# A change to a kernel

A Trainium2 kernel in Tile. Each change is traced through the code before it is run; then its result is given, and at the end why.

## The inputs

From the reference program:

~~~python
D_MODEL = 1024
BATCH = 1
SEQ = 256
DEPTH = 1
HEAD_DIM = 64
GRID_W = 64
NA_HEADS = 8
NA_WIN_ROWS = 8
NA_WIN_COLS = 16
NA_QCOL_BLOCK = 16
NA_KCOL_BLOCK = NA_QCOL_BLOCK + NA_WIN_COLS
DIL_CONFIGS = ((128, 1), (512, 4), (2048, 16))
DIL_HEADS_PER_GROUP = 4
DIL_N_GROUPS = len(DIL_CONFIGS)
DIL_QBLOCK = 64
ROT_DIM = HEAD_DIM // 4
ROPE_THETA = 500000.0
NA_WIDTH = NA_HEADS * HEAD_DIM
DIL_WIDTH = DIL_N_GROUPS * DIL_HEADS_PER_GROUP * HEAD_DIM
DIL_OUT_WIDTH = DIL_HEADS_PER_GROUP * HEAD_DIM
IN_WIDTH = 3 * NA_WIDTH + 3 * DIL_WIDTH + 2 * D_MODEL
PEER_HEADS = 8
PEER_NKEYS = 128
PEER_NEXPERTS = PEER_NKEYS * PEER_NKEYS
PEER_QDIM = 256
PEER_TOPK = 16
PEER_CHUNK = 256
PLE_DIM = 256
RMS_EPS = 1e-6
CHUNK = 64
Q_BLOCK = 128
MIX_WIDTH = D_MODEL
POOL_WIDTH = MIX_WIDTH // 2
POOL_WINDOWS = (2, 4, 8, 16)
POOL_GROUPS = len(POOL_WINDOWS)
POOL_GROUP_DIM = POOL_WIDTH // POOL_GROUPS
ATTN_WIDTH = MIX_WIDTH - POOL_WIDTH
DIFF_HEAD_DIM = 64
D_FF = 2816
EPS = 1e-6
def setup_inputs(seed=0):
    out = dict(first_inputs(seed))
    for name, value in second_inputs(seed + 1).items():
        if name != "x":
            out[name + "_2"] = value
    return out
def setup_inputs(seed=0):
    import zlib
    import numpy as np
    out = dict(_drawn_inputs(seed))
    spreads = {}
    factors = {'qk_norm_na': 3.072,
     'qk_norm_dil': 3.832,
     'norm_ple': 5.058,
     'lambda_q1_2': 2.919,
     'conv_b_2': 5.147,
     'pool_scale_2': 2.752,
     'attn_norm_g_2': 3.005,
     'norm_ffn_g_2': 3.534}
    for name, (base, spread) in spreads.items():
        noise = np.random.default_rng([zlib.crc32(name.encode()), seed]).standard_normal(out[name].shape)
        drawn = base * np.exp(spread * noise) if base else spread * noise
        out[name] = jnp.asarray(drawn.astype(out[name].dtype))
    for name, factor in factors.items():
        out[name] = (out[name] * factor).astype(out[name].dtype)
    return out
~~~

## The kernel

This version passes the check below. Parts that the changes do not touch are left out, as marked.

~~~python
from contextlib import ExitStack, contextmanager, nullcontext
import numpy as np
import concourse.bass as bass
import concourse.tile as tile
from concourse import mybir
from concourse._compat import with_exitstack
F32 = mybir.dt.float32
F32R = mybir.dt.float32r
F16 = mybir.dt.float16
BF = mybir.dt.bfloat16
I32 = mybir.dt.int32
U32 = mybir.dt.uint32
AF = mybir.ActivationFunctionType
OP = mybir.AluOpType
AX = mybir.AxisListType
PSUM = bass.MemoryType.PSUM
P = 128
S = 256
D = 1024
KD = D // P
EPS = 1e-6
NEG = -1.0e30
NKEY = 128
TOPK = 16
NROUTE = 48
NFIRST = 112
TAIL = 2
GGATE = 0
QSTEP = 2
USTEP = 1
STEPS = (2, 2, 2)
WIDTH = (2, 3)
MIX_ORDER = (4, 5, 6, 0, 1, 2, 3, 7)
GSCALE = 16384.0
NPAIR = 22
G_MIX, G_FFN, G_PLE, G_MIX2, G_FFN2 = 0, 8, 16, 24, 32
QK_NA, QK_DIL, P_SCALE, A_GAIN, CONV_W, CONV_B = 40, 42, 44, 48, 52, 184
N_SMALL = 228
C_ID, C_BONE, C_INVF = 0, 128, 256
N_CONST = 257
ROW = [TOPK // (r + 1) for r in range(TOPK)]
OFF = [sum(ROW[:r]) for r in range(TOPK)]
NCAND = sum(ROW)
class HL:
    def __init__(self, hi, lo):
        self.hi, self.lo = hi, lo
    def __getitem__(self, i):
        return HL(self.hi[i], self.lo[i])
class Stream:
    def __init__(self, ctx, tc, nc, units, raw_bufs=4, part_bufs=3):
        self.tc, self.nc, self.units = tc, nc, units
        self.raw_bufs, self.ahead = raw_bufs, part_bufs - 1
        self.raw_pool = ctx.enter_context(tc.tile_pool(name="wraw", bufs=raw_bufs))
        self.part_pool = ctx.enter_context(tc.tile_pool(name="wpart", bufs=part_bufs))
        self.raw, self.part = {}, {}
        self.loaded = self.split_to = self.used = 0
    def load(self, n):
        while self.loaded < min(n, len(self.units)):
            src = self.units[self.loaded]
            w = src.shape[1]
            r = self.raw_pool.tile([P, 1024], F32, name="wr", tag="wr")
            self.nc.sync.dma_start(r[:, :w], src)
            self.raw[self.loaded] = (r, w)
            self.loaded += 1
    def split(self, n):
        while self.split_to < min(n, len(self.units)):
            i = self.split_to
            self.load(i + 1)
            r, w = self.raw.pop(i)
            hi = self.part_pool.tile([P, 1024], F32R, name="wh", tag="wh")
            lo = self.part_pool.tile([P, 1024], F32R, name="wl", tag="wl")
            self.last = [self.nc.scalar.activation(hi[:, :w], r[:, :w], AF.Copy).ins,
                         self.nc.vector.tensor_tensor(lo[:, :w], r[:, :w], hi[:, :w].bitcast(F32), op=OP.subtract).ins]
            self.part[i] = HL(hi, lo)
            self.split_to += 1
            self.load(self.split_to + self.raw_bufs)
    @contextmanager
    def first(self):
        with self.tc.issue_after(self.last[0]), self.tc.issue_after(self.last[1]):
            yield
    def get(self, ahead=None):
        i = self.used
        self.split(i + 1 + (self.ahead if ahead is None else ahead))
        self.used += 1
        return self.part.pop(i)
class Background:
    def __init__(self, stream):
        self.stream = stream
        self.jobs = []
        self.width = 1
    def add(self, gen):
        self.jobs.append(gen)
    def step(self, n=1):
        for _ in range(n):
            done = []
            for job in self.jobs[:self.width]:
                try:
                    with self.stream.first():
                        next(job)
                except StopIteration:
                    done.append(job)
            self.jobs = [j for j in self.jobs if j not in done]
    def drain(self):
        while self.jobs:
            self.step()
def run(gen):
    for _ in gen:
        pass
@with_exitstack
def block_kernel(ctx, tc, nc, a, out, dbg=None):
    TT, TS, STT, ACT = nc.vector.tensor_tensor, nc.vector.tensor_scalar, nc.vector.scalar_tensor_tensor, nc.scalar.activation
    MM = nc.tensor.matmul
    def debug(name, ap):
        if dbg is not None and name in dbg:
            nc.sync.dma_start(dbg[name], ap)
    cst = ctx.enter_context(tc.tile_pool(name="cst", bufs=1))
    keep = ctx.enter_context(tc.tile_pool(name="keep", bufs=1))
    pmm = ctx.enter_context(tc.tile_pool(name="pmm", bufs=2, space=PSUM))
    ptr = ctx.enter_context(tc.tile_pool(name="ptr", bufs=2, space=PSUM))
    nc.scalar.preload_act_table_set("natural_log_exp_and_others")
    x = keep.tile([P, 2, D], F32, name="x")
    ident = cst.tile([P, P], F32, name="ident")
    nc.scalar.dma_start(ident, a["con"][:, :P])
    for n in range(2):
        for t in range(2):
            c = slice(n * 512, (n + 1) * 512)
            nc.sync.dma_start(x[:, t, c], a["x"][t][:, c])
    small = cst.tile([P, N_SMALL], F32, name="small")
    nc.scalar.dma_start(small, a["small"])
    eps = cst.tile([P, 1], F32, name="eps")
    nc.vector.memset(eps, EPS)
    ones = cst.tile([P, P], F32, name="ones")
    nc.vector.memset(ones, 1.0)
    mhalf = cst.tile([P, 2], F32, name="mhalf")
    nc.vector.memset(mhalf, -0.5)
    identb = cst.tile([P, P], BF, name="identb")
    nc.vector.tensor_copy(identb, ident)
    order = []
    order += [a["w_v"][i] for i in range(10)]
    order += [a["w_q"][i] for i in range(20)]
    order += [a["w_g"][i] for i in range(16)]
    order += [a["w_br"][0]]
    for i in range(KD):
        if i + 1 < KD:
            order.append(a["w_br"][i + 1])
        if i < KD - TAIL:
            order.append(a["w_out"][i])
    order += [a["w_out"][i] for i in range(KD - TAIL, KD)]
    order += [a["w_query"][i] for i in range(16)]
    order += [a["u"][i] for i in range(NKEY)]
    order += [a["v"][i] for i in range(NKEY)]
    order += [a["w_ple"][i] for i in range(2)]
    order += [a["w_ple_gate"][i] for i in range(KD)]
    order += [a["w2_vp"][i] for i in range(4)]
    order += [a["w2_qk"][i] for i in range(8)]
    order += [a["w2_vp"][4 + i] for i in range(4)]
    order += [a["w_o"][k] for k in MIX_ORDER]
    for g in range(NPAIR):
        order += [a["w_up"][g], a["w_up"][NPAIR + g]]
        if 0 < g < NPAIR - TAIL + 1:
            order.append(a["w_down"][g - 1])
    order += [a["w_down"][g] for g in range(NPAIR - TAIL, NPAIR)]
    st = Stream(ctx, tc, nc, order, raw_bufs=4, part_bufs=3)
    st.load(4)
    bg = Background(st)
    hT = HL(keep.tile([P, KD, S], F32R, name="h_hi"), keep.tile([P, KD, S], F32R, name="h_lo"))
    def mm3(o, l, r, start, stop):
        MM(o, lhsT=l.hi, rhs=r.hi, start=start, stop=False)
        MM(o, lhsT=l.hi, rhs=r.lo, start=False, stop=False)
        MM(o, lhsT=l.lo, rhs=r.hi, start=False, stop=stop)
    def split(dst, src):
        ins = ACT(dst.hi, src, AF.Copy)
        TT(dst.lo, src, dst.hi.bitcast(F32), op=OP.subtract)
        return ins
    def even_odd(ap):
        return ap.rearrange("p (t n) -> p n t", t=2)
    def in_order(ap):
        return ap.rearrange("p (n t) -> p n t", t=2)
    def rms_rstd(pool):
        ss = pool.tile([P, 2, 2], F32, name="ss")
        rstd = pool.tile([P, 2], F32, name="rstd")
        junk = pool.tile([P, 512], F32, name="junk", bufs=1)
        for n in range(2):
            for t in range(2):
                ACT(junk, x[:, t, n * 512:(n + 1) * 512], AF.Square, scale=1.0 / 32, accum_out=ss[:, n, t:t + 1])
        STT(ss[:, 0, :], ss[:, 0, :], EPS, ss[:, 1, :], op0=OP.add, op1=OP.add)
        nc.gpsimd.tensor_tensor(rstd, ss[:, 0, :], mhalf, op=OP.pow)
        return rstd
    class Norm:
        def __init__(self, g0, ordered=False):
            self.g0, self.ordered, self.tiles = g0, ordered, {}
        def transposes(self, t, n):
            for k2 in (2 * n, 2 * n + 1):
                if k2 not in self.tiles:
                    self.tiles[k2] = ptr.tile([P, 2, S], F32, name="tr", tag="mm")
                for j in range(2):
                    k = 2 * k2 + j
                    nc.tensor.transpose(self.tiles[k2][:, j, t * P:(t + 1) * P], x[:, t, k * P:(k + 1) * P], ident)
        def evacuate(self, n):
            for k in range(4 * n, 4 * n + 4):
                g = small[:, self.g0 + k:self.g0 + k + 1]
                src, dst = self.tiles[k // 2][:, k % 2, :], hT[:, k, :]
                if self.ordered:
                    src, dst = even_odd(src), HL(in_order(dst.hi), in_order(dst.lo))
                ACT(dst.hi, src, AF.Identity, scale=g)
                STT(dst.lo, src, g, dst.hi.bitcast(F32), op0=OP.mult, op1=OP.subtract)
        def rest(self):
            self.transposes(1, 1)
            self.evacuate(1)
    def token_row(pool, rstd, ordered=False):
        dg = pool.tile([P, 2, P], F32, name="dg", bufs=1)
        for t in range(2):
            TS(dg[:, t, :], ident, rstd[:, t:t + 1], None, op0=OP.mult)
        p = ptr.tile([P, S], F32, name="row", tag="mm")
        MM(p, lhsT=ones, rhs=dg, start=True, stop=True)
        row = pool.tile([P, S], F32, name="row", bufs=1)
        if ordered:
            ACT(in_order(row), even_odd(p), AF.Copy)
        else:
            ACT(row, p, AF.Copy)
        return row
    def rescale(pool, row, dst, bufs=2):
        for k in range(0, KD, 2):
            r = pool.tile([P, 2, S], F32, name="rsc", bufs=bufs)
            TT(r, hT.hi[:, k:k + 2, :].bitcast(F32), hT.lo[:, k:k + 2, :].bitcast(F32), op=OP.add)
            TT(r, r, row[:, None, :].to_broadcast([P, 2, S]), op=OP.mult)
            split(dst[:, k:k + 2, :], r)
    def feature_unit(o, w, rhs, half=None):
        for k in range(KD):
            if k == KD // 2 and half is not None:
                half()
            mm3(o, w[:, k * P:(k + 1) * P], rhs[:, k, :], k == 0, k == KD - 1)
    def new_acc():
        return [pacc.tile([P, 512], F32, name=f"acc{i}") for i in range(4)]
    def token_unit(acc, w, lhs, k, first, last):
        for t in range(2):
            for n in range(2):
                mm3(acc[2 * t + n], lhs[:, k, t * P:(t + 1) * P], w[:, n * 512:(n + 1) * 512], first, last)
    def finish(acc, lhs_k, add, norm=None):
        ws = [st.get(2 - i) for i in range(len(lhs_k))]
        quarters = [(t, n) for n in range(2) for t in range(2)]
        for b, (t, n) in enumerate(quarters):
            for i, w in enumerate(ws):
                l, k = lhs_k[i]
                mm3(acc[2 * t + n], l[:, k, t * P:(t + 1) * P], w[:, n * 512:(n + 1) * 512], False, i == len(ws) - 1)
            add(t, n)
            if norm is not None and b:
                norm.transposes(*quarters[b - 1])
                if b == 2:
                    norm.evacuate(0)
    def token_stage(acc, lhs, ks, add, norm, first=None):
        for i, k in enumerate(ks[:-TAIL]):
            token_unit(acc, st.get(0 if first and not i else None), lhs, k, i == 0, False)
            if first and not i:
                first()
        finish(acc, [(lhs, k) for k in ks[-TAIL:]], add, norm)
    def add_to_x(acc):
        def add(t, n):
            c = slice(n * 512, (n + 1) * 512)
            TT(x[:, t, c], x[:, t, c], acc[2 * t + n], op=OP.add)
        return add
    with ExitStack() as ph:
        big = ph.enter_context(tc.tile_pool(name="b1", bufs=1))
# ... lines 264 to 270 left out
        bones = big.tile([P, P], F32, name="bones")
        nc.sync.dma_start(bones, a["con"][:, C_BONE:C_BONE + P])
        rot = big.tile([P, 2, S], F32, name="rot")
        nc.sync.dma_start(rot, a["rot"])
        mask = big.tile([P, 2, 512], BF, name="mask")
        with tc.tile_pool(name="mraw", bufs=1) as nr:
            mraw = nr.tile([P, 1024], F32, name="mraw")
            nc.sync.dma_start(mraw, a["dil_mask"])
            nc.vector.tensor_copy(mask.rearrange("p a b -> p (a b)"), mraw)
        wk = ph.enter_context(tc.tile_pool(name="w1", bufs=2))
        qkd = big.tile([P, 2, 6, S], F32, name="qkd")
        qka = big.tile([P, 2, 4, S], F32, name="qka")
        vv = big.tile([P, 2, 1280], F32, name="vv")
        gates = big.tile([P, 16, S], F32, name="gates")
        o_na = HL(big.tile([P, 4, S], F32R, name="ona_h"), big.tile([P, 4, S], F32R, name="ona_l"))
        o_dil = HL(big.tile([P, 2, S], F32R, name="odil_h"), big.tile([P, 2, S], F32R, name="odil_l"))
        banks = ExitStack()
        psc = banks.enter_context(tc.tile_pool(name="psc", bufs=2, space=PSUM))
        def head_norm(raw, sq, dst, g0, rope):
            ss = ptr.tile([P, 2, S], F32, name="tr", tag="mm")
            MM(ss, lhsT=bones, rhs=sq, start=True, stop=True)
            yield
            rs = wk.tile([P, 2, S], F32, name="rs")
            ACT(rs, ss, AF.Ln, scale=1.0 / 64, bias=eps)
            ACT(rs, rs, AF.Exp, scale=-0.5)
            qn = wk.tile([P, 2, S], F32, name="qn") if rope else dst
# ... lines 297 to 299 left out
            if rope:
                r2 = wk.tile([P, 2, S], F32, name="r2")
                nc.vector.stream_shuffle(r2, qn, [i + 8 if i < 8 else i - 8 if i < 16 else i for i in range(32)])
                TT(qn, qn, rot[:, 0:1, :].to_broadcast([P, 2, S]), op=OP.mult)
                TT(r2, r2, rot[:, 1:2, :].to_broadcast([P, 2, S]), op=OP.mult)
                TT(dst, qn, r2, op=OP.add)
        def scores():
            return psc.tile([P, 1024], F32, name="sc")
        def dilated(j):
            po, cj = 64 * (j % 2), j // 2
            row = slice(po, po + 64)
            sc = scores()
            for qt in range(2):
                q = slice(qt * P, (qt + 1) * P)
                o = sc[:, qt * 512:(qt + 1) * 512]
                MM(o, lhsT=identb, rhs=mask[:, qt, :], start=True, stop=False)
                MM(o[:, :S], lhsT=qkd[row, 0, cj, q], rhs=qkd[row, 1, cj, :], start=False, stop=False)
                for g in (1, 2):
                    MM(o[:, (g + 1) * P:(g + 2) * P], lhsT=qkd[row, 0, 2 * g + cj, q], rhs=qkd[row, 1, 2 * g + cj, q], start=False, stop=g == 2)
            yield
            mx = wk.tile([P, 8], F32, name="mx")
            nc.vector.tensor_reduce(mx[:, 0:2], sc.rearrange("p (a b) -> p a b", a=2), axis=AX.X, op=OP.max)
            TS(mx[:, 2:4], mx[:, 0:2], -0.125, None, op0=OP.mult)
            pr = wk.tile([P, 2, 512], F32, name="pr", tag="pr")
            for qt in range(2):
                ACT(pr[:, qt, :], sc[:, qt * 512:(qt + 1) * 512], AF.Exp, scale=0.125, bias=mx[:, 2 + qt:3 + qt], accum_out=mx[:, 4 + qt:5 + qt])
            nc.vector.reciprocal(mx[:, 6:8], mx[:, 4:6])
            for qt in range(2):
                TS(pr[:, qt, :], pr[:, qt, :], mx[:, 6 + qt:7 + qt], None, op0=OP.mult)
            yield
            pT = wk.tile([P, 4, S], F32, name="pT", tag="pT")
            for qt in range(2):
                p = ptr.tile([P, 4, P], F32, name="tr", tag="mm")
                for i in range(4):
                    nc.tensor.transpose(p[:, i, :], pr[:, qt, i * P:(i + 1) * P], ident)
                yield
                ACT(pT[:, :, qt * P:(qt + 1) * P], p, AF.Copy)
            pv = ptr.tile([P, S], F32, name="pv", tag="mm")
            c = 512 + j * 64
            for kt in range(2):
                MM(pv[row, :], lhsT=vv[:, kt, c:c + 64], rhs=pT[:, kt, :], start=kt == 0, stop=False)
            for g in (1, 2):
                for t in range(2):
                    q = slice(t * P, (t + 1) * P)
                    MM(pv[row, q], lhsT=vv[:, t, c + g * S:c + g * S + 64], rhs=pT[:, g + 1, q], start=False, stop=g == 2 and t == 1)
            yield
            split(HL(o_dil.hi[row, cj, :], o_dil.lo[row, cj, :]), pv[row, :])
        def neighbourhood(hp):
            bias = wk.tile([P, 4, S], F32, name="pr", tag="pr")
            nc.sync.dma_start(bias, a["na_bias"][hp])
            yield
            sc = scores()
            for i in range(4):
                hh, qt = divmod(i, 2)
                po = 64 * hh
                MM(sc[:, i * S:(i + 1) * S], lhsT=qka[po:po + 64, 0, hp, qt * P:(qt + 1) * P],
                   rhs=qka[po:po + 64, 1, hp, :], start=True, stop=True)
            yield
            pr = bias.rearrange("p a b -> p (a b)")
            STT(pr, sc, 0.125, pr, op0=OP.mult, op1=OP.add)
            mx = wk.tile([P, 12], F32, name="mxn")
            nc.vector.tensor_reduce(mx[:, 0:4], pr.rearrange("p (a b) -> p a b", a=4), axis=AX.X, op=OP.max, negate=True)
            for i in range(4):
                ACT(pr[:, i * S:(i + 1) * S], pr[:, i * S:(i + 1) * S], AF.Exp, bias=mx[:, i:i + 1], accum_out=mx[:, 4 + i:5 + i])
            nc.vector.reciprocal(mx[:, 8:12], mx[:, 4:8])
            for i in range(4):
                TS(pr[:, i * S:(i + 1) * S], pr[:, i * S:(i + 1) * S], mx[:, 8 + i:9 + i], None, op0=OP.mult)
            yield
            pT = wk.tile([P, 2, 2, S], F32, name="pTn", tag="pT")
            for hh in range(2):
                for qt in range(2):
                    p = ptr.tile([P, 2, P], F32, name="trn", tag="mm")
                    for kt in range(2):
                        c = (2 * hh + qt) * S + kt * P
                        nc.tensor.transpose(p[:, kt, :], pr[:, c:c + P], ident)
                    yield
                    ACT(pT[:, hh, :, qt * P:(qt + 1) * P], p, AF.Copy)
            pv = ptr.tile([P, S], F32, name="pvn", tag="mm")
            for hh in range(2):
# ... lines 379 to 381 left out
            yield
            neighbourhood.last = split(o_na[:, hp, :], pv)
        hP = mT = HL(big.tile([P, KD, S], F32R, name="hp_h"), big.tile([P, KD, S], F32R, name="hp_l"))
        for i in range(5):
            ps = pmm.tile([P, 2, S], F32, name="mm", tag="mm")
# ... lines 387 to 403 left out
        def heads(raw, sq, dst, g0, rope, jobs):
            yield from head_norm(raw, sq, dst, g0, rope)
            for job in jobs:
                bg.add(job)
        bg.width = WIDTH[0]
        late = ()
        for i in range(10):
            ps = pmm.tile([P, 2, S], F32, name="mm", tag="mm")
# ... lines 412 to 416 left out
            raw = wk.tile([P, 2, S], F32, name="raw", bufs=3)
            ACT(raw, ps, AF.Copy)
            sq = wk.tile([P, 2, S], F32, name="sq", bufs=3)
# ... lines 420 to 426 left out
        for i in range(8):
            ps = pmm.tile([P, 2, S], F32, name="mm", tag="mm")
# ... lines 429 to 437 left out
        pacc = banks.enter_context(tc.tile_pool(name="pacc", bufs=1, space=PSUM))
# ... lines 439 to 441 left out
        def branch(c):
            w = st.get()
            ps = pmm.tile([P, 2, S], F32, name="mm", tag="mm")
            for k in range(4):
                mm3(ps[:, 0, :], w[:, k * P:(k + 1) * P], o_na[:, k, :], k == 0, k == 3)
            for k in range(2):
                mm3(ps[:, 1, :], w[:, (4 + k) * P:(5 + k) * P], o_dil[:, k, :], k == 0, k == 1)
            m = wk.tile([P, 2, S], F32, name="mg")
            TT(m, ps, gates[:, c::8, :], op=OP.mult)
            ms = wk.tile([P, S], F32, name="ms")
            TT(ms, m[:, 0, :], m[:, 1, :], op=OP.add)
            split(mT[:, c, :], ms)
# ... lines 454 to 463 left out
    with ExitStack() as ph:
        big = ph.enter_context(tc.tile_pool(name="b2", bufs=1))
        wk = ph.enter_context(tc.tile_pool(name="w2", bufs=2))
        G = big.tile([P, NFIRST, S], F32, name="G")
        sel = big.tile([P, 4, S], F16, name="sel")
        iota4 = big.tile([P, NKEY, 4], F16, name="iota4")
# ... lines 470 to 472 left out
        def scratch(n, shape=None, dtype=F32):
            v = work[:, used[0]:used[0] + n]
            used[0] += n
            if dtype != F32:
                v = v.bitcast(dtype)
            if shape is not None:
                names = "abcd"[:len(shape)]
                v = v.rearrange(f"p ({' '.join(names)}) -> p {' '.join(names)}", **dict(zip(names, shape)))
            return v
        class Scratch:
            @staticmethod
            def tile(shape, dtype, name, bufs=1):
                return scratch(int(np.prod(shape[1:])), tuple(shape[1:]) if len(shape) > 2 else None, dtype)
# ... lines 486 to 504 left out
        sm = big.tile([P, 8], F32, name="sm")
# ... lines 506 to 509 left out
        nc.vector.tensor_copy(identh, ident)
        def top16(src, vals, idx):
            nc.vector.max(vals[:, 0:8], src)
            nc.vector.max_index(idx[:, 0:8], vals[:, 0:8], src)
            nc.vector.match_replace(src, vals[:, 0:8], src, -3.0e38)
            nc.vector.max(vals[:, 8:16], src)
            nc.vector.max_index(idx[:, 8:16], vals[:, 8:16], src)
        def lists(i):
            for t in range(2):
                for j in range(2):
                    yield
                    top16(sS[t][:, 2 * i + j, :], vs[t][:, i, j, :], ixs[t][:, i, j, :])
        def scores(i):
            p = ptr.tile([P, 2, 2, NKEY], F32, name="trs", tag="mm")
            for t in range(2):
                for j in range(2):
                    MM(p[:, t, j, :], lhsT=qT[:, 2 * i + j, t * P:(t + 1) * P], rhs=kT[:, j, :], start=True, stop=True)
            for t in range(2):
                ACT(sS[t][:, 2 * i:2 * i + 2, :], p[:, t], AF.Identity, scale=rstd[:, t:t + 1])
            bg.add(lists(i))
        normed = ExitStack()
        hp = normed.enter_context(tc.tile_pool(name="hp", bufs=1))
        hP = HL(hp.tile([P, KD, S], F32R, name="hp_h"), hp.tile([P, KD, S], F32R, name="hp_l"))
        bg.width = 1
        for i in range(8):
            ps = pmm.tile([P, 2, S], F32, name="mm", tag="mm")
            for j in range(2):
                bg.step(QSTEP)
                if i or j:
                    feature_unit(ps[:, j, :], st.get(), hT)
                else:
                    feature_unit(ps[:, j, :], st.get(0), hT, norm.rest)
                if i and not j:
                    scores(i - 1)
            if i == 0:
                rstd = rms_rstd(Scratch)
            ACT(qT[:, 2 * i:2 * i + 2, :], ps, AF.Copy)
            if i == 2:
                rescale(Scratch, token_row(Scratch, rstd), hP)
                assert used[0] <= 72 * S
        def tree(m, out):
            for n in (8, 4, 2):
                TT(m[:, :, :n], m[:, :, :n], m[:, :, n:2 * n], op=OP.add)
            TT(out, m[:, :, 0], m[:, :, 1], op=OP.add)
        def routing(t):
# ... lines 555 to 562 left out
            for h in range(8):
                top16(cand[:, h, :], sc[:, h, :], pos[:, h, :])
                yield
            TT(sc2, sc, sc[:, :, 0:1].to_broadcast([P, 8, TOPK]), op=OP.subtract)
            ACT(sc2, sc2, AF.Exp)
            nc.vector.tensor_reduce(sm, sc2, axis=AX.X, op=OP.add)
            nc.vector.reciprocal(sm, sm)
            TT(gate.rearrange("p k h -> p h k"), sc2, sm[:, :, None].to_broadcast([P, 8, TOPK]), op=OP.mult)
            fh = fx.rearrange("p a r h -> p h a r")
            nc.vector.tensor_copy(fh, ix)
            nc.vector.tensor_copy(posf.rearrange("p k h -> p h k"), pos)
            yield
            d1 = prod[:, 0, 0, :, :]
            TT(d1[:, 1:, :], fx[:, 0, 1:, :], fx[:, 0, :-1, :], op=OP.subtract)
            nc.vector.tensor_copy(fx[:, 0, 1:, :], d1[:, 1:, :])
            full = [P, TOPK, TOPK, 8]
            per_row = lambda r: r[:, :, None, :].to_broadcast(full)
# ... lines 580 to 586 left out
            tree(prod, ids)
            TT(r2, posf, ids[:, 1], op=OP.subtract)
            yield
            TT(reached, per_slot(r2), per_row(rows[:, 2]), op=OP.is_equal)
# ... lines 591 to 594 left out
            p = ptr.tile([P, 2, P], F16, name="tri", tag="mm")
            for i in range(2):
                nc.tensor.transpose(p[:, i, :], ids[:, i].rearrange("p k h -> p (k h)"), identh)
            pg = ptr.tile([P, P], F32, name="trr", tag="mm")
            nc.tensor.transpose(pg, gate.rearrange("p k h -> p (k h)"), ident)
            yield
            sl = slice(t * P, (t + 1) * P)
            ACT(sel[:, 0:2, sl], p, AF.Copy)
            ACT(sel[:, 2, sl], pg, AF.Copy, scale=GSCALE)
            STT(sel[:, 3, sl], pg, GSCALE, sel[:, 2, sl], op0=OP.mult, op1=OP.subtract)
        def gate_group(g, n):
            sl = slice(4 * g, 4 * g + 4)
            full = [P, 2, NKEY, 4]
            o = wk.tile([P, 4, NKEY, 4], F16, name="onehot", tag="act")
            TT(o[:, :2], iota4[:, None, :, :].to_broadcast(full), sel[:, 0:2, None, sl].to_broadcast(full), op=OP.is_equal)
            TT(o[:, 2:], o[:, 1:2].to_broadcast(full), sel[:, 2:4, None, sl].to_broadcast(full), op=OP.mult)
            p = ptr.tile([P, 4, NKEY], F32, name="trg", tag="mm")
# ... lines 612 to 614 left out
            gates = p.rearrange("p t e -> p e t")
            for part, lo, hi in ((G, 0, NFIRST), (G2, NFIRST, NKEY)):
                m = min(max(n, lo), hi)
                if m > lo:
                    STT(part[:, :m - lo, sl], gates[:, lo:m], 1.0 / GSCALE, part[:, :m - lo, sl], op0=OP.mult, op1=OP.mult)
                if m < hi:
                    ACT(part[:, m - lo:, sl], gates[:, m:hi], AF.Copy, scale=1.0 / GSCALE)
        def slot(i):
            return G[:, i, :] if i < NFIRST else G2[:, i - NFIRST, :]
        done = 0
        for i in range(NKEY):
            ps = pmm.tile([P, 2, S], F32, name="mm", tag="mm")
            feature_unit(ps[:, 0, :], st.get(), hP if i < 8 else hT)
            if i == 0:
                scores(7)
                for t in range(2):
                    bg.add(routing(t))
            if i == 2:
                for d, r in ((hT.hi, hP.hi), (hT.lo, hP.lo)):
                    ACT(d, r.bitcast(F32), AF.Copy)
            if i == 7:
                normed.close()
                G2 = ph.enter_context(tc.tile_pool(name="G2", bufs=1)).tile([P, NKEY - NFIRST, S], F32, name="G2")
            n = 4 * done
            if n:
                ge = wk.tile([P, S], F32, name="ge")
# ... lines 641 to 644 left out
            if i < NROUTE:
                bg.step(USTEP)
            else:
                bg.drain()
                goal = min(S // 4, (i + 1 - NROUTE) * (S // 4) // (NKEY - 3 - NROUTE))
                while done < goal:
                    with st.first() if GGATE else nullcontext():
                        gate_group(done, i + 1)
                    done += 1
        acc = new_acc()
        held = []
        for i in range(NKEY):
            if i % 2 == 0:
                av = wk.tile([P, 2, 2, S], F32R, name="av", tag="act")
                av = HL(av[:, 0], av[:, 1])
                split(av, G[:, i:i + 2, :] if i < NFIRST else G2[:, i - NFIRST:i + 2 - NFIRST, :])
            if i < NKEY - TAIL:
                token_unit(acc, st.get(), av, i % 2, i == 0, False)
            else:
                held.append((av, i % 2))
        norm = Norm(G_PLE)
        finish(acc, held, add_to_x(acc), norm)
        debug("x2", x)
    with ExitStack() as ph:
        big = ph.enter_context(tc.tile_pool(name="b3", bufs=1))
        wk = ph.enter_context(tc.tile_pool(name="w3", bufs=2))
        praw = big.tile([P, 2, S], F32, name="praw")
        nc.sync.dma_start(praw, a["p"])
        pT = HL(big.tile([P, 2, S], F32R, name="p_h"), big.tile([P, 2, S], F32R, name="p_l"))
        split(pT, praw)
        pp = big.tile([P, 4, 512], F32, name="pp")
        wp = [st.get(2), st.get(2)]
        for i in range(4):
            t, n = divmod(i, 2)
            ps = pmm.tile([P, 512], F32, name="pp", tag="mm")
            for k in range(2):
                mm3(ps, pT[:, k, t * P:(t + 1) * P], wp[k][:, n * 512:(n + 1) * 512], k == 0, k == 1)
            ACT(pp[:, i, :], ps, AF.Copy)
        acc = new_acc()
        sg = big.tile([P, 4, 512], F32, name="sg")
        rstd = None
        def begin():
            nonlocal rstd
            norm.rest()
            rstd = rms_rstd(wk)
        def add(t, n):
            i, c = 2 * t + n, slice(n * 512, (n + 1) * 512)
            ACT(sg[:, i, :], acc[i], AF.Sigmoid, scale=rstd[:, t:t + 1])
            TT(sg[:, i, :], sg[:, i, :], pp[:, i, :], op=OP.mult)
            TT(x[:, t, c], x[:, t, c], sg[:, i, :], op=OP.add)
        norm2 = Norm(G_MIX2, ordered=True)
        token_stage(acc, hT, range(KD), add, norm2, begin)
        banks.close()
        debug("x3", x)
    with ExitStack() as ph:
        big = ph.enter_context(tc.tile_pool(name="b4", bufs=1))
        wk = ph.enter_context(tc.tile_pool(name="w4", bufs=2))
        invf = big.tile([P, 1], F32, name="invf")
        nc.sync.dma_start(invf, a["con"][:, C_INVF:])
        posi = big.tile([P, S], I32, name="posi")
        nc.sync.dma_start(posi, a["positions"].partition_broadcast(P))
        ang = big.tile([P, S], F32, name="ang")
        nc.vector.tensor_copy(ang, posi)
        TS(ang, ang, invf, None, op0=OP.mult)
        rnd = big.tile([P, S], F32, name="rnd")
# ... lines 710 to 713 left out
        for bits in (3, 11, 19, None):
            c = rest if bits is None else np.floor(rest * 2.0 ** (bits + 2)) / 2.0 ** (bits + 2)
            rest -= c
            STT(ang, rnd, -float(np.float32(c)), ang, op0=OP.mult, op1=OP.add)
        trig = big.tile([P, 2, S], F32, name="trig")
        wrap = big.tile([P, S], F32, name="wrap")
# ... lines 720 to 726 left out
        lamr = big.tile([P, 4, 64], F32, name="lamr")
        nc.sync.dma_start(lamr, a["lam"].rearrange("a b -> (a b)").partition_broadcast(P))
        lam = big.tile([P, 4], F32, name="lam")
        lj = big.tile([P, 64], F32, name="lj")
# ... lines 731 to 733 left out
        lam_init = 0.8 - 0.6 * float(np.exp(-0.0))
        TT(lam[:, 2:3], lam[:, 0:1], lam[:, 1:2], op=OP.subtract)
        TS(lam[:, 3:4], lam[:, 2:3], lam_init, None, op0=OP.add)
        lamc = lam[:, 3:4]
        cm = big.tile([P, P], F32, name="cm")
        nc.sync.dma_start(cm, a["chunk_mask"])
        cmb = big.tile([P, P], BF, name="cmb")
        nc.vector.tensor_copy(cmb, cm)
        band = big.tile([P, 4, 2, S], F32, name="band")
        nc.sync.dma_start(band, a["band"])
        pw = big.tile([P, 4, P], F32, name="pw")
        nc.sync.dma_start(pw, a["pool_w"])
        qk = big.tile([P, 2, 4, S], F32, name="qk")
        vp = big.tile([P, 2, 2, 512], F32, name="vp")
        mix = HL(big.tile([P, KD, S], F32R, name="mx_h"), big.tile([P, KD, S], F32R, name="mx_l"))
        banks = ExitStack()
        psc = banks.enter_context(tc.tile_pool(name="psc", bufs=2, space=PSUM))
        def rope(raw, dst):
            r2 = wk.tile([P, 2, S], F32, name="r2")
            nc.vector.stream_shuffle(r2, raw, [i ^ 16 for i in range(32)])
            r1 = wk.tile([P, 2, S], F32, name="r1")
            TT(r1, raw, trig[:, 0:1, :].to_broadcast([P, 2, S]), op=OP.mult)
            TT(r2, r2, trig[:, 1:2, :].to_broadcast([P, 2, S]), op=OP.mult)
            TT(dst, r1, r2, op=OP.add)
        def differential(h):
            base = psc.tile([P, 2, 512], F32, name="sc")
            for qt in range(2):
                e = P * (qt + 1)
                sc = base[:, :, qt * P:qt * P + e]
                for n in range(2):
                    po = 64 * n
                    MM(sc[:, n, :], lhsT=qk[po:po + 64, 0, h, qt * P:(qt + 1) * P], rhs=qk[po:po + 64, 1, h, :e], start=True, stop=False)
                    MM(sc[:, n, e - P:], lhsT=identb, rhs=cmb, start=False, stop=True)
            yield
            attn = []
            for qt in range(2):
                e = P * (qt + 1)
                sc = base[:, :, qt * P:qt * P + e]
                mx = wk.tile([P, 8], F32, name="mxd")
                nc.vector.tensor_reduce(mx[:, 0:2], sc, axis=AX.X, op=OP.max)
                TS(mx[:, 2:4], mx[:, 0:2], -0.125, None, op0=OP.mult)
                pr = wk.tile([P, 2, e], F32, name=f"prd{qt}")
                for n in range(2):
                    ACT(pr[:, n, :], sc[:, n, :], AF.Exp, scale=0.125, bias=mx[:, 2 + n:3 + n], accum_out=mx[:, 4 + n:5 + n])
                nc.vector.reciprocal(mx[:, 6:8], mx[:, 4:6])
                TT(mx[:, 7:8], mx[:, 7:8], lamc, op=OP.mult)
                TS(pr[:, 1, :], pr[:, 1, :], mx[:, 7:8], None, op0=OP.mult)
                STT(pr[:, 0, :], pr[:, 0, :], mx[:, 6:7], pr[:, 1, :], op0=OP.mult, op1=OP.subtract)
                attn.append(pr)
            yield
            p = ptr.tile([P, 3, P], F32, name="tra", tag="mm")
            nc.tensor.transpose(p[:, 0, :], attn[0][:, 0, :], ident)
            for kt in range(2):
                nc.tensor.transpose(p[:, 1 + kt, :], attn[1][:, 0, kt * P:(kt + 1) * P], ident)
            yield
            aT = wk.tile([P, 3, P], F32, name="aT")
            ACT(aT, p, AF.Copy)
            yield
            po_ = ptr.tile([P, 2, P], F32, name="tro", tag="mm")
            hc = slice(h * P, (h + 1) * P)
            MM(po_[:, 0, :], lhsT=aT[:, 0, :], rhs=vp[:, 0, 0, hc], start=True, stop=True)
            for kt in range(2):
                MM(po_[:, 1, :], lhsT=aT[:, 1 + kt, :], rhs=vp[:, 0, kt, hc], start=kt == 0, stop=kt == 1)
            yield
            s2 = wk.tile([P, 4], F32, name="s2")
            on = wk.tile([P, 2, P], F32, name="on")
# ... lines 800 to 806 left out
            p = ptr.tile([P, S], F32, name="trx", tag="mm")
            for qt in range(2):
                nc.tensor.transpose(p[:, qt * P:(qt + 1) * P], on[:, qt, :], ident)
            yield
            of = wk.tile([P, S], F32, name="of")
            TS(even_odd(of), in_order(p), small[:, A_GAIN + h:A_GAIN + h + 1], 1.0 - lam_init, op0=OP.mult, op1=OP.mult)
            split(mix[:, 4 + h, :], of)
        def pooling(g):
            p = ptr.tile([P, S], F32, name="trp", tag="mm")
# ... lines 816 to 818 left out
            dT = wk.tile([P, S], F32, name="dT")
            ACT(dT, p, AF.Copy)
            yield
            p = ptr.tile([P, S], F32, name="trq", tag="mm")
            MM(p, lhsT=pw[:, g, :], rhs=dT, start=True, stop=True)
            yield
            of = wk.tile([P, S], F32, name="of")
            TS(of, p, small[:, P_SCALE + g:P_SCALE + g + 1], None, op0=OP.mult)
            split(mix[:, g, :], of)
        def token_block(which, c):
            nonlocal rstd
            ps = pmm.tile([P, 2, S], F32, name="mm", tag="mm")
# ... lines 831 to 844 left out
            if begins:
                row = token_row(wk, rms_rstd(wk), True)
                p = ptr.tile([P, 2, P], F32, name="trr", tag="mm")
                for t in range(2):
                    nc.tensor.transpose(p[:, t, :], row[:, t * P:(t + 1) * P], ident)
                rstd = wk.tile([P, 2], F32, name="rstdn")
# ... lines 851 to 857 left out
        for h in range(4):
            ps = pmm.tile([P, 2, S], F32, name="mm", tag="mm")
# ... lines 860 to 862 left out
            raw = wk.tile([P, 2, S], F32, name="raw", bufs=3)
# ... lines 864 to 875 left out
        pacc = banks.enter_context(tc.tile_pool(name="pacc", bufs=1, space=PSUM))
# ... lines 877 to 881 left out
    with ExitStack() as ph:
        big = ph.enter_context(tc.tile_pool(name="b5", bufs=1))
        wk = ph.enter_context(tc.tile_pool(name="w5", bufs=2))
        fg = big.tile([P, D], F32, name="fg")
# ... lines 886 to 888 left out
        held = []
        for g in range(NPAIR + 1):
            if g < NPAIR:
                ys, up = [], []
                for j in range(2):
                    ct = j * NPAIR + g
                    ps = (ptr if j else pmm).tile([P, 1, S], F32, name="up", tag="mm")
# ... lines 896 to 904 left out
                for j, (ps, taps, ct) in enumerate(up):
                    y = wk.tile([P, S], F32, name=f"y{j}")
                    u = wk.tile([P, S], F32, name=f"u{j}")
# ... lines 908 to 912 left out
                sl = wk.tile([P, S], F32, name="sl")
                ACT(sl, ys[0], AF.Silu)
                sm = wk.tile([P, S], F32, name="sm")
                TT(even_odd(sm), in_order(sl), in_order(ys[1]), op=OP.mult)
                cur = HL(wk.tile([P, 1, S], F32R, name="f_h", bufs=4), wk.tile([P, 1, S], F32R, name="f_l", bufs=4))
# ... lines 918 to 926 left out
        for t in range(2):
            y = wk.tile([P, D], F32, name="yo")
# ... lines 929 to 933 left out
EVEN_ODD = np.concatenate([np.arange(0, S, 2), np.arange(1, S, 2)])
ROPE = np.tile(np.concatenate([np.arange(16) + o for o in (0, 32, 16, 48)]), 2)
def _cols(w):
    k, n = w.shape
    return w.reshape(k // P, P, n // P, P).transpose(2, 1, 0, 3).reshape(n // P, P, k)
def _blocks(w):
    n = w.shape[1]
    return w.reshape(2, 4, P, n // S, S).transpose(3, 0, 2, 1, 4).reshape(n // S * 2, P, 4 * S)
def _per_partition(v):
    return np.asarray(v).reshape(-1, P).T
# ... lines 944 to 1002 left out
    con = np.zeros((P, N_CONST), np.float32)
# ... lines 1004 to 1014 left out
def kernel(**inputs):
    import concourse.bacc as bacc
    from concourse.bass_utils import run_bass_kernel_spmd
    arrays = _arrays(inputs)
    nc = bacc.Bacc("TRN2", target_bir_lowering=False, num_devices=1)
    a = {n: nc.dram_tensor(f"in_{n}_dram", v.shape, mybir.dt.from_np(v.dtype), kind="ExternalInput").ap() for n, v in arrays.items()}
    out = nc.dram_tensor("out_0_dram", (2, P, D), F32, kind="ExternalOutput").ap()
    with tile.TileContext(nc) as tc:
        block_kernel(tc, nc, a, out)
    r = run_bass_kernel_spmd(nc, [{f"in_{n}_dram": v for n, v in arrays.items()}], core_ids=[0])
    return r.results[0]["out_0_dram"].transpose(1, 0, 2).reshape(1, S, D)
~~~

## The check

Each version is built for the chip and then run in the instruction-level simulator with its race detector on. The run must end, and the outputs must be finite and agree with the reference within bounds. A version can fail by a data race, a semaphore race, a deadlock, NaN or inf, wrong values, a read of memory that it has not written, or a refusal by the build. The simulator fills memory that was never written with NaN and refuses most reads of bytes that still belong to an earlier tile. Tile gives a tile its slot at its first write; tiles of one tag take their slots in the order in which the code first writes them, while other ready work may be reordered; a deadlock over slots is found when the kernel is built.

## Change 1, to the kernel above

~~~diff
--- before.py
+++ after.py
@@ -25,6 +25,7 @@
 NROUTE = 48
 NFIRST = 112
 TAIL = 2
+WARM = 8
 GGATE = 0
 QSTEP = 2
 USTEP = 1
@@ -54,12 +55,15 @@
         self.part_pool = ctx.enter_context(tc.tile_pool(name="wpart", bufs=part_bufs))
         self.raw, self.part = {}, {}
         self.loaded = self.split_to = self.used = 0
+    def pieces(self, i, w):
+        return [slice(0, w)] if i else [slice(0, w // 2), slice(w // 2, w)]
     def load(self, n):
         while self.loaded < min(n, len(self.units)):
             src = self.units[self.loaded]
             w = src.shape[1]
             r = self.raw_pool.tile([P, 1024], F32, name="wr", tag="wr")
-            self.nc.sync.dma_start(r[:, :w], src)
+            for c in self.pieces(self.loaded, w):
+                self.nc.sync.dma_start(r[:, c], src[:, c])
             self.raw[self.loaded] = (r, w)
             self.loaded += 1
     def split(self, n):
@@ -69,8 +73,9 @@
             r, w = self.raw.pop(i)
             hi = self.part_pool.tile([P, 1024], F32R, name="wh", tag="wh")
             lo = self.part_pool.tile([P, 1024], F32R, name="wl", tag="wl")
-            self.last = [self.nc.scalar.activation(hi[:, :w], r[:, :w], AF.Copy).ins,
-                         self.nc.vector.tensor_tensor(lo[:, :w], r[:, :w], hi[:, :w].bitcast(F32), op=OP.subtract).ins]
+            for c in self.pieces(i, w):
+                self.last = [self.nc.scalar.activation(hi[:, c], r[:, c], AF.Copy).ins,
+                             self.nc.vector.tensor_tensor(lo[:, c], r[:, c], hi[:, c].bitcast(F32), op=OP.subtract).ins]
             self.part[i] = HL(hi, lo)
             self.split_to += 1
             self.load(self.split_to + self.raw_bufs)
@@ -103,6 +108,24 @@
     def drain(self):
         while self.jobs:
             self.step()
+class Order:
+    def __init__(self, tc, nc):
+        self.tc, self.nc, self.start = tc, nc, None
+        self.engines = [e.engine for e in (nc.tensor, nc.vector, nc.scalar)]
+    def begin(self):
+        if self.start is None:
+            self.start = len(self.nc.cur_bb.bb.instructions)
+    def end(self):
+        if self.start is None:
+            return
+        last = {}
+        for i in self.nc.cur_bb.bb.instructions[self.start:]:
+            if i.engine in self.engines:
+                if i.engine in last:
+                    info = mybir.DependencyInfo(mybir.DependencyClass.NoSync, mybir.DependencyReason.DATA)
+                    self.tc.add_manual_dep(i, last[i.engine].name, info, reason="order")
+                last[i.engine] = i
+        self.start = None
 def run(gen):
     for _ in gen:
         pass
@@ -117,52 +140,59 @@
     keep = ctx.enter_context(tc.tile_pool(name="keep", bufs=1))
     pmm = ctx.enter_context(tc.tile_pool(name="pmm", bufs=2, space=PSUM))
     ptr = ctx.enter_context(tc.tile_pool(name="ptr", bufs=2, space=PSUM))
-    nc.scalar.preload_act_table_set("natural_log_exp_and_others")
     x = keep.tile([P, 2, D], F32, name="x")
-    ident = cst.tile([P, P], F32, name="ident")
-    nc.scalar.dma_start(ident, a["con"][:, :P])
-    for n in range(2):
+    def load_x(n):
         for t in range(2):
             c = slice(n * 512, (n + 1) * 512)
             nc.sync.dma_start(x[:, t, c], a["x"][t][:, c])
+    ident = cst.tile([P, P], F32, name="ident")
+    nc.scalar.dma_start(ident, a["con"][:, :P])
+    load_x(0)
     small = cst.tile([P, N_SMALL], F32, name="small")
     nc.scalar.dma_start(small, a["small"])
+    nc.scalar.preload_act_table_set("natural_log_exp_and_others")
     eps = cst.tile([P, 1], F32, name="eps")
     nc.vector.memset(eps, EPS)
     ones = cst.tile([P, P], F32, name="ones")
     nc.vector.memset(ones, 1.0)
+    p = ptr.tile([P, P], F32, name="warm", tag="mm")
+    for i in range(WARM):
+        nc.tensor.matmul(p, lhsT=ones, rhs=ones, start=True, stop=True)
     mhalf = cst.tile([P, 2], F32, name="mhalf")
     nc.vector.memset(mhalf, -0.5)
     identb = cst.tile([P, P], BF, name="identb")
     nc.vector.tensor_copy(identb, ident)
-    order = []
-    order += [a["w_v"][i] for i in range(10)]
-    order += [a["w_q"][i] for i in range(20)]
-    order += [a["w_g"][i] for i in range(16)]
-    order += [a["w_br"][0]]
+    units = []
+    units += [a["w_v"][i] for i in range(10)]
+    units += [a["w_q"][i] for i in range(20)]
+    units += [a["w_g"][i] for i in range(16)]
+    units += [a["w_br"][0]]
     for i in range(KD):
         if i + 1 < KD:
-            order.append(a["w_br"][i + 1])
+            units.append(a["w_br"][i + 1])
         if i < KD - TAIL:
-            order.append(a["w_out"][i])
-    order += [a["w_out"][i] for i in range(KD - TAIL, KD)]
-    order += [a["w_query"][i] for i in range(16)]
-    order += [a["u"][i] for i in range(NKEY)]
-    order += [a["v"][i] for i in range(NKEY)]
-    order += [a["w_ple"][i] for i in range(2)]
-    order += [a["w_ple_gate"][i] for i in range(KD)]
-    order += [a["w2_vp"][i] for i in range(4)]
-    order += [a["w2_qk"][i] for i in range(8)]
-    order += [a["w2_vp"][4 + i] for i in range(4)]
-    order += [a["w_o"][k] for k in MIX_ORDER]
+            units.append(a["w_out"][i])
+    units += [a["w_out"][i] for i in range(KD - TAIL, KD)]
+    units += [a["w_query"][i] for i in range(16)]
+    units += [a["u"][i] for i in range(NKEY)]
+    units += [a["v"][i] for i in range(NKEY)]
+    units += [a["w_ple"][i] for i in range(2)]
+    units += [a["w_ple_gate"][i] for i in range(KD)]
+    units += [a["w2_vp"][i] for i in range(4)]
+    units += [a["w2_qk"][i] for i in range(8)]
+    units += [a["w2_vp"][4 + i] for i in range(4)]
+    units += [a["w_o"][k] for k in MIX_ORDER]
     for g in range(NPAIR):
-        order += [a["w_up"][g], a["w_up"][NPAIR + g]]
+        units += [a["w_up"][g], a["w_up"][NPAIR + g]]
         if 0 < g < NPAIR - TAIL + 1:
-            order.append(a["w_down"][g - 1])
-    order += [a["w_down"][g] for g in range(NPAIR - TAIL, NPAIR)]
-    st = Stream(ctx, tc, nc, order, raw_bufs=4, part_bufs=3)
+            units.append(a["w_down"][g - 1])
+    units += [a["w_down"][g] for g in range(NPAIR - TAIL, NPAIR)]
+    st = Stream(ctx, tc, nc, units, raw_bufs=4, part_bufs=3)
+    st.load(1)
+    load_x(1)
     st.load(4)
     bg = Background(st)
+    order = Order(tc, nc)
     hT = HL(keep.tile([P, KD, S], F32R, name="h_hi"), keep.tile([P, KD, S], F32R, name="h_lo"))
     def mm3(o, l, r, start, stop):
         MM(o, lhsT=l.hi, rhs=r.hi, start=start, stop=False)
@@ -184,6 +214,7 @@
             for t in range(2):
                 ACT(junk, x[:, t, n * 512:(n + 1) * 512], AF.Square, scale=1.0 / 32, accum_out=ss[:, n, t:t + 1])
         STT(ss[:, 0, :], ss[:, 0, :], EPS, ss[:, 1, :], op0=OP.add, op1=OP.add)
+        order.end()
         nc.gpsimd.tensor_tensor(rstd, ss[:, 0, :], mhalf, op=OP.pow)
         return rstd
     class Norm:
@@ -237,6 +268,7 @@
             for n in range(2):
                 mm3(acc[2 * t + n], lhs[:, k, t * P:(t + 1) * P], w[:, n * 512:(n + 1) * 512], first, last)
     def finish(acc, lhs_k, add, norm=None):
+        order.begin()
         ws = [st.get(2 - i) for i in range(len(lhs_k))]
         quarters = [(t, n) for n in range(2) for t in range(2)]
         for b, (t, n) in enumerate(quarters):
@@ -673,7 +705,7 @@
         pT = HL(big.tile([P, 2, S], F32R, name="p_h"), big.tile([P, 2, S], F32R, name="p_l"))
         split(pT, praw)
         pp = big.tile([P, 4, 512], F32, name="pp")
-        wp = [st.get(2), st.get(2)]
+        wp = [st.get(1), st.get(1)]
         for i in range(4):
             t, n = divmod(i, 2)
             ps = pmm.tile([P, 512], F32, name="pp", tag="mm")
~~~

### Trace

1. Hunks in the diff's order.
   - `WARM = 8`: a constant.
   - `pieces`, `load`, `split`: unit 0 of the weight stream is loaded and split in two column halves; tags wr, wh, wl.
   - `class Order`: chains PE, DVE and ACT instructions between `begin()` and `end()` with NoSync edges.
   - Prologue: `load_x` replaces the x loop, the table preload moves, and 8 matmuls go into a `ptr` tile of tag mm.
   - The list `order` becomes `units`; `st.load(1)`, `load_x(1)`, `st.load(4)`; `order` is now an `Order`.
   - `rms_rstd` calls `order.end()` after its STT; `finish` calls `order.begin()`.
   - `wp = [st.get(1), st.get(1)]` instead of `get(2)` twice.

2. Unit 0 in halves. With `w = 1024` (`r` is [P, 1024]), `pieces(0, 1024)` gives 0:512 and 512:1024. Together the two DMAs write all columns that the two ACT and two DVE instructions read. For i = 1 and every later unit one slice 0:w remains. The index in `load` is `self.loaded` before its increment and in `split` is `i`, both the unit number. Does `last` exist before `first()` uses it? It is assigned in every loop trip and keeps the second half's pair, which is the later one. The half-tile subtract reads `hi[:, c]`, written by the ACT just before it, so nothing unwritten is read.

3. Load sequence. `load(1)` issues unit 0, `load_x(1)` fills columns 512:1024 of x for both t, and `load(4)` issues units 1 to 3 into the other three raw slots. `load_x(0)` covered columns 0:512. All of x is written, and readers of the second half carry tracked dependencies. No location is loaded twice.

4. Warm matmuls. `ones` is memset before them and is [128, 128] F32. The output is 128 fp32 columns, 512 bytes, in one bank. Each has `start=True, stop=True`, so nothing accumulates. All run on PE; the Trainium skill's PSUM page says matmuls land in issue order, so eight overwrites of one tile do not collide. The tile is never read, and its slot returns after the eighth. The name `p` in the outer function is harmless, since the printed nested functions that use `p` assign their own.

5. Preload. The table preload now follows two DMA starts on the scalar queue and still precedes the first ACT in the code. The back end's own placement of table loads, which the skill describes, is not affected by a queue neighbour.

6. Renaming. `units` receives every append, in the old sequence, and goes to `Stream`. `order` is bound before any `rms_rstd` or `finish` call, so the closures find an `Order`. No printed line uses the old list afterwards.

7. Can the chains deadlock? Each edge goes from an instruction to the previous one of the same engine in code order, so edges alone form no cycle. Trouble arises only where an instruction waits for a slot whose release needs an instruction later in the code on a chained path. Each window from `finish` to the next `rms_rstd` needs that test.

8. Window inside `finish`. With TAIL = 2 the calls are `get(2)` and `get(1)`. If the tail units are n and n+1, the first splits through n+2, and the second asks for n+1+1+1 = n+3 units, the same bound. Three part slots hold n, n+1 and n+2. Their previous holders are consumed by matmuls earlier in the code. The norm fits too: b=1 writes `ptr` tiles 0 and 1, b=2 completes and evacuates them, b=3 starts tiles 2 and 3 in the freed slots.

9. Window from the expert stage into the gate stage. After `finish`, wp0 is already split. The first `get(1)` splits wp1, in a slot freed by finish's matmuls. The second has used = 1 within this group and asks for wp0, wp1 and gate0: three tiles, three slots. The old second `get(2)` would also have split gate1, waiting for wp0's slot. That slot needs all four trips of matmuls, trip 2 needs a `pmm` slot, and that needs `ACT(pp[:, 0, :], ...)`, later on the ACT chain. The new argument avoids that cycle.

10. The rest of that window. The four `pp` trips use `pmm` with two buffers: trips 0 and 1 fill both, trips 2 and 3 reuse them after ACT copies earlier in code. `ptr` still holds norm tiles 2 and 3, and no line there asks for another. `token_stage` then does `get(0)`: gate0 is present and no split occurs. Its matmuls read hT[:, 0], evacuated at b=2. `begin()` runs `rest()`, then `rms_rstd`, where the chain ends. The `acc` banks come free by the earlier `add_to_x`. No later instruction is needed.

11. Window into the query stage. At i=0, j=0, `get(0)` uses the unit split in `finish`, with `norm.rest` at k=4. Its first four k read hT[:, 0:4], already evacuated. For j=1 `get()` asks for units 1, 2 and 3; unit 3 takes unit 0's slot, whose matmuls precede in code. `bg.step` has no printed job there. Then `rms_rstd` closes the chain before the ACT copy of ps. Setup lines left out here could ask for `ptr`; not guessed.

12. Windows into the second mixer and the feed-forward. The printed setup up to `token_block` uses DVE, ACT and DMA but no `ptr` tile. The weight calls in `token_block` and lines 896 to 904 are left out, so their slot counts cannot be formed. The final `finish` opens a window that the last `rms_rstd` closes.

13. Do the edges remove synchronisation? They are added as NoSync dependencies and no printed line deletes a tracked one. How the builder merges a NoSync edge with an existing data edge between neighbours is unknown; no verdict rests on it. `end()` comes before the GpSimd pow, which reads `ss` through its own tracked dependency.

14. Weighing. No fault was found on printed lines. The riskiest change is the forced program order against three part slots and two `ptr` slots; at its tightest place `wp = [st.get(1), st.get(1)]` keeps the count at three. What remains is a slot cycle in left-out lines, which would appear as a deadlock at build. The forecast is a pass.

Verdict before the run: it passes the check (chance of passing: 77 in 100).

### Result

The version passed the check.

## Why change 1 passed

A near version deadlocked:

~~~text
DeadlockException: Deadlock detected!
Tile wh_11331 (needed by I-11333, InstActivation from kernel.py::77) is waiting for a slot of tag 'wh' (without tag= or offset=, a tile's tag is its name) of pool 'wpart' (bufs=3); all of that tag's slots are held by wh_11245, wh_11319, wh_11325.
Tile pp_11353 (needed by I-11354, InstMatmult from kernel.py::198) is waiting for a slot of tag 'mm' of pool 'pmm' (bufs=2); all of that tag's slots are held by pp_11337, pp_11345.
[cut]
~~~

From that version to this one:

~~~diff
--- before.py
+++ after.py
@@ -706,5 +706,5 @@
         split(pT, praw)
         pp = big.tile([P, 4, 512], F32, name="pp")
-        wp = [st.get(2), st.get(2)]
+        wp = [st.get(1), st.get(1)]
         for i in range(4):
             t, n = divmod(i, 2)
~~~

The riskiest place is the stretch between `finish` of the expert stage and the next `rms_rstd`. There `order.begin()` and `order.end()` chain the ACT instructions in code order by NoSync edges, and pool `wpart` has three slots per tag.

With `get(2)` twice, the first call splits through gate0, which makes wp0, wp1 and gate0: all three slots. The second call, at `used` one higher, also splits gate1. Its `wh` needs wp0's slot, which is free only after the matmuls of all four `pp` trips. Trip 2 needs a `pmm` slot, released by `ACT(pp[:, i, :], ps, AF.Copy)` of trip 0, and the chain puts that ACT behind gate1's split.

The message shows both halves: `wh_11331`, needed by an InstActivation, waits on three held `wh` tiles (likely wp0, wp1, gate0), and `pp_11353`, likely trip 2, waits on `pp_11337` and `pp_11345`.

`wp = [st.get(1), st.get(1)]` stops the second call at gate0, so three tiles sit in three slots. The kernel before the change also had `get(2)` twice, but no ACT chain, so the copies could go ahead of the waiting split. The deciding rule, slots given at first write plus the order edges, comes from the check's description, the code and the message.

The trace in hindsight. The forecast was right. Step 9 decided it: it counted three tiles for three slots and described the cycle that the message reports, down to trip 2; the ACT copy that closes it is not in the printed part of the message. One slip is in step 12: it counts ACT among the engines of the printed setup, but no printed setup line outside a function body uses ACT. Nothing rests on it. Steps 8 to 11 recount correctly, including `get(2)` and `get(1)` in `finish` both ending at the same unit.

Step 2's width of 1024 for unit 0 rests on the tile's shape, since `_arrays` is partly left out; the two halves cover any width. Steps 11 and 12 rested partly on left-out lines, and the pass settles their doubt about a slot cycle there, and step 13's about merging NoSync edges as far as the simulator sees. The chip was not run.

To carry over. When a change pins an engine's instructions to code order, recount each prefetch inside that stretch: the release of a slot it waits for must not need an instruction later in the chain, through every other pool on the way.
